# A change to a kernel

A Trainium2 kernel in raw Bass. Each change is traced through the code before it is run; then its result is given, and at the end why.

## The inputs

From the reference program:

~~~python
D_MODEL = 1024
BATCH = 1
SEQ = 2048
DEPTH = 2
DEC_BATCH = 8
DEC_SEQ = 8
PAST_LEN = 16384
PAGE_SIZE = 128
N_EVEN = (DEPTH + 1) // 2
N_ODD = DEPTH // 2
RET_HEADS = 4
RET_DK = 64
RET_DV = 128
RET_CHUNK = 64
RET_ROPE_BASE = 10000.0
RET_Q = RET_HEADS * RET_DK
RET_V = RET_HEADS * RET_DV
RWKV_HEADS = 8
RWKV_N = 64
RWKV_W = RWKV_HEADS * RWKV_N
RWKV_LORA_W = 64
RWKV_LORA_A = 64
RWKV_GN_EPS = 64e-5
SHIFT_W = 3 * RWKV_W + RWKV_LORA_W + RWKV_LORA_A
GDN_HEADS = 8
GDN_DK = 128
GDN_DV = 128
GDN_CONV = 4
GDN_CHUNK = 64
GDN_QK = GDN_HEADS * GDN_DK
GDN_VW = GDN_HEADS * GDN_DV
GDN_QKV = 2 * GDN_QK + GDN_VW
E_IN = 2 * RET_Q + 2 * RET_V + SHIFT_W + RWKV_W
E_MIX = RET_V + RWKV_W
O_IN = GDN_QKV + GDN_VW + 2 * GDN_HEADS
O_MIX = GDN_VW
NORM_EPS = 1e-6
L2_EPS = 1e-12
kernel_name = 'hybrid_retention_rwkv7_gdn_step'
~~~

The reference program's inputs, by name, type and shape:

~~~text
x_prompt: float32 [1, 2048, 1024]
x_sample: float32 [8, 8, 1024]
state_ret: float32 [1, 8, 4, 64, 128]
state_rwkv: float32 [1, 8, 8, 64, 64]
state_shift: float32 [1, 8, 1664]
state_gdn: float32 [1, 8, 8, 128, 128]
state_conv: float32 [1, 8, 3, 3072]
norm_e: float32 [1, 1024]
w_in_e: float32 [1, 1024, 3712]
rwkv_mu: float32 [1, 1664]
rwkv_w0: float32 [1, 512]
rwkv_w2: float32 [1, 64, 512]
rwkv_a0: float32 [1, 512]
rwkv_a2: float32 [1, 64, 512]
rwkv_kk: float32 [1, 512]
rwkv_ka: float32 [1, 512]
rwkv_rk: float32 [1, 8, 64]
rwkv_ln_w: float32 [1, 512]
rwkv_ln_b: float32 [1, 512]
ret_norm_w: float32 [1, 512]
w_out_e: float32 [1, 1024, 1024]
norm_o: float32 [1, 1024]
w_in_o: float32 [1, 1024, 4112]
gdn_conv_w: float32 [1, 4, 3072]
gdn_a_log: float32 [1, 8]
gdn_dt_bias: float32 [1, 8]
gdn_norm_w: float32 [1, 128]
w_out_o: float32 [1, 1024, 1024]
final_norm: float32 [1024]
~~~

## The kernel

This version passes the check below. Parts that the changes do not touch are left out, as marked.

~~~python
import concourse.bass as bass
import numpy as np
from concourse import mybir
from contextlib import ExitStack
F32 = mybir.dt.float32
F32R = mybir.dt.float32r
ALU = mybir.AluOpType
ACT = mybir.ActivationFunctionType
AXX = mybir.AxisListType.X
P = 128
D = 1024
KD = D // P
SEQ, DEC_B, DEC_T = 2048, 8, 8
# ... lines 14 to 21 left out
RH, RDK, RDV = 4, 64, 128
WH, WN = 8, 64
# ... lines 24 to 26 left out
GH, GD = 8, 128
NQ = 3 * GH
GCONV = 4
# ... lines 30 to 45 left out
def project_phase(nc, name, x, norm_row, w_in, tok_cols, ch_groups, tok_out, ch_out, first_block, zero_rows=None):
    ch_blocks = sum(ch_groups)
    cols = tok_cols + ch_blocks * P
    wide = tok_cols // D * D
    rest = tok_cols - wide
    R = 2
# ... lines 52 to 62 left out
    with ctx:
        def sb(n, shape):
            return ctx.enter_context(nc.sbuf_tensor(f"{name}_{n}", shape, F32))
        def sem(n):
            return new_semaphore(nc, sems, f"{name}_{n}")
# ... lines 68 to 71 left out
        ident = sb("ident", [P, P])
# ... lines 73 to 163 left out
        def copy_half(eng, copy, done, second, m, subs, g, what):
# ... lines 165 to 171 left out
            else:
                n = b * N if kind == "ch" else a * rest
                p0 = second * (P // 2)
# ... lines 175 to 179 left out
        def _(act):
# ... lines 181 to 194 left out
            for j in range(R):
                act.sem_inc(s_ca[j], 1)
# ... lines 197 to 215 left out
        def _(dve):
# ... lines 217 to 255 left out
            dve.sem_inc(s_tc, 1)
            dve.sem_inc(s_xn, 1)
            for j in range(R):
                dve.sem_inc(s_cv[j], 1)
# ... lines 260 to 272 left out
        def _(pe):
# ... lines 274 to 315 left out
            pe.sem_inc(s_tr, 1)
# ... lines 317 to 327 left out
def bc1(ap, n):
    shape = list(ap.shape)
    return ap.unsqueeze(1).to_broadcast([shape[0], n] + shape[1:])
LEVELS = [1 << j for j in range(7)]
def seg_tables(seg):
    t = np.arange(P)
    same = (t[:, None] // seg) == (t[None, :] // seg)
# ... lines 335 to 351 left out
def level_tables():
    t = np.arange(P)
    eye = np.eye(P, dtype=np.float32)
    off = [((t[:, None] // (2 * b) == t[None, :] // (2 * b)) & (t[:, None] // b % 2 == 1) & (t[None, :] // b % 2 == 0))
           .astype(np.float32) for b in LEVELS]
    return np.concatenate([off[0].T + eye] + [o + eye for o in off[1:]] + [eye], 1)
def first_blocks(dve, nc, IL, TT, lev, done):
    dve.drain()
    nc.vector.tensor_tensor(IL[:], IL[:], bc1(lev[:, 7 * P:8 * P], 8), ALU.add)
# ... lines 361 to 366 stand in the diff
def seq_table():
    t = np.arange(P)
    return np.stack([t // DEC_T == q for q in range(DEC_B)], 1).astype(np.float32)
def rotary_table():
    half = RDK // 2
    step = np.arange(half, dtype=np.float32) * (np.float32(1.0) / np.float32(half - 1))
    inv = np.float32(1.0) / (10000.0 ** step.astype(np.float64)).astype(np.float32)
    pos = np.concatenate([np.arange(SEQ), np.tile(PAST + np.arange(DEC_T), DEC_B), np.zeros(P - NS)]).astype(np.float32)
    ang = (pos[:, None] * inv[None, :]).astype(np.float32)
    return np.concatenate([np.cos(ang), np.sin(ang)], 1).astype(np.float32)
# ... lines 377 to 380 left out
def mix_even_phase(nc, t_in, out):
    ctx = ExitStack()
    sems = []
    with ctx:
        def sb(n, shape):
            return ctx.enter_context(nc.sbuf_tensor(f"me_{n}", shape, F32))
        def sem(n):
            return new_semaphore(nc, sems, f"me_{n}")
        tok = [sb(f"tok{j}", [P, E_TOK]) for j in range(2)]
        sh = [sb(f"sh{j}", [P, NSH, P + 1]) for j in range(2)]
        rot = [sb(f"rot{j}", [P, RDK]) for j in range(2)]
# ... lines 392 to 394 left out
        lev = sb("lev", [P, LT_COLS])
        pair = sb("pair", [P, 2])
        seqs = sb("seqs", [P, DEC_B])
# ... lines 398 to 401 left out
        ident = lev[:, 7 * P:8 * P]
        def T(name):
# ... lines 404 to 434 left out
        IL = sb("IL", [P, WH, P])
        G2T = sb("G2T", [P, WH, P])
        MG = sb("MG", [P, WH, 2, P])
        TT = sb("TT", [P, WH, 2, P])
        X = sb("X", [P, WH, P])
# ... lines 440 to 461 left out
        bk = [ctx.enter_context(nc.psum_tensor(f"me_b{j}", [P, 512], F32)) for j in range(8)]
        def heads(ap, b):
            return ap[:].rearrange("p (h c) -> p h c", c=b)
# ... lines 465 to 468 left out
        E = {n: sem(n) for n in (
            "rotated qk_turned qkT_written q_scaled k_scaled scores_ready att_written o_ready o_copied "
            "ret_delta_ready ret_state_new xs_ready lora_in lora_ready kk_raw squares_ready "
            "gates_tanh lora_tanh decays_ready exps_ready k_ready bonus_in sums_ready n2_ready factors_ready turned_ready tok_written "
            "gates_ready first_T first_turned T_written rhs_ready rhs_copied u_ready u_scaled y_ready y_copied "
            "wk_delta_ready wk_state_new centered y_squared stats_ready roots_ready rstd_ready ret_mixed mixed "
# ... lines 475 to 479 left out
        s_px = [sem(f"X{q}_ready") for q in range(2)]
        s_pxc = [sem(f"X{q}_masked") for q in range(2)]
        s_pt = [sem(f"T{q}_ready") for q in range(2)]
        s_ptc = [sem(f"T{q}_written") for q in range(2)]
# ... lines 484 to 500 left out
        class Tile:
# ... lines 502 to 504 left out
            def wait(self, name):
                self.e.wait_ge(E[name], self.n1)
            def before(self, name):
                self.e.wait_ge(E[name], self.n0)
# ... lines 509 to 526 left out
        def levels_of(t):
            return [b for b in LEVELS[1:] if b < (DEC_T if t.sample else P)]
        @block.sync
        def _(sp):
# ... lines 531 to 534 left out
            def load_x(j, row):
                sp.dma_start(x_sb[j][:], t_in["x"][bass.ds(row, P), :]).then_inc(s_x[j], 16)
# ... lines 537 to 566 left out
            for half in range(2):
                p0 = 64 * half
# ... lines 569 to 652 left out
        def _(act):
            def A(o, i, f, **kw):
                return nc.scalar.activation(o, i, f, **kw)
# ... lines 656 to 713 left out
            def level(t, k, top):
                for q in range(2):
                    act.wait_ge(s_pt[q], t.lv + (k + 1))
                    if top:
                        last_op = A(TT[:, 4 * q:4 * q + 4, 1, :], heads(bk[4 + 2 * q], P), ACT.Copy)
                    else:
                        for c in range(2):
                            last_op = A(TT[:, 4 * q + 2 * c:4 * q + 2 * c + 2].rearrange("p h w c -> p (h w c)"),
                                        bk[4 + 2 * q + c][:], ACT.Copy)
                    last_op.then_inc(s_ptc[q], 1)
# ... lines 724 to 730 left out
            def main(prev, t, nxt):
# ... lines 732 to 734 left out
                levels = levels_of(t)
# ... lines 736 to 772 left out
        def _(dve):
            def tt(o, a, b, op):
                return nc.vector.tensor_tensor(o, a, b, op)
# ... lines 776 to 779 left out
            M, AD, SU = ALU.mult, ALU.add, ALU.subtract
# ... lines 781 to 856 left out
            def ret_state(t):
                if not t.sample:
                    t.wait("ret_delta_ready")
                    for b in range(2):
                        for half in range(2):
                            p0 = 64 * half
# ... lines 863 to 891 left out
            def level(t, k, b):
                at = LEVELS.index(b) * P
                for q in range(2):
                    dve.wait_ge(s_px[q], t.lv + (k + 1))
                    tt(X[:, 4 * q:4 * q + 4, :], heads(bk[2 + q], P), bc1(lev[:, at:at + P], 4), M).then_inc(s_pxc[q], 1)
# ... lines 897 to 949 left out
            def main(prev, t, nxt):
# ... lines 951 to 986 left out
                if not t.sample:
                    t.wait("wk_delta_ready")
                    for half in range(2):
                        p0 = 64 * half
# ... lines 991 to 1017 left out
            def values(n):
# ... lines 1019 to 1023 left out
                else:
                    at = 512 + (n - WH) * RDV
# ... lines 1026 to 1029 left out
            for n in range(WH + RH):
# ... lines 1031 to 1041 left out
                if n >= WH:
                    h = n - WH
                    dve.wait_ge(s_mu, n + 1)
                    p0 = 64 * (h % 2)
# ... lines 1046 to 1054 left out
        def _(pe):
            def mm(o, l, r, start=True, stop=True):
                return nc.tensor.matmul(o, l, r, start=start, stop=stop)
            def turn(o, i):
                return nc.tensor.transpose(o, i, ident)
# ... lines 1060 to 1076 left out
            def scores(t):
                t.wait("lora_tanh")
                for h in range(RH):
                    b, p0 = h // 2, 64 * (h % 2)
# ... lines 1081 to 1097 left out
            def ret_out(t):
                v = tok[t.half]
                if t.sample:
# ... lines 1101 to 1103 left out
                    for h in range(RH):
                        b, p0 = h // 2, 64 * (h % 2)
# ... lines 1106 to 1132 left out
            def product(t, banks, side, done):
                for k in range(0, 4, 2):
                    for b in (k, k + 1):
                        for h in range(2):
                            p0 = 64 * h
# ... lines 1138 to 1141 left out
            def products(t):
# ... lines 1143 to 1152 left out
                t.wait("first_T")
# ... lines 1154 to 1156 left out
                last_op.then_inc(E["first_turned"], 1)
                t.wait("T_written")
                pe.wait_ge(s_p2c, t.four + 4)
            def level_X(t, k):
                for q in range(2):
                    if k:
                        pe.wait_ge(s_ptc[q], t.lv + k)
                    for h in range(4 * q, 4 * q + 4):
                        last_op = mm(bk[2 + q][:, h % 4 * P:(h % 4 + 1) * P], IL[:, h, :], TT[:, h, 0, :])
                    last_op.then_inc(s_px[q], 1)
            def level_T(t, k, top):
                for q in range(2):
                    pe.wait_ge(s_pxc[q], t.lv + (k + 1))
                    for h in range(4 * q, 4 * q + 4):
                        if not top:
                            o = bk[4 + 2 * q + h % 4 // 2]
                            c = h % 2 * 256
                            mm(o[:, c:c + P], TT[:, h, 1, :], X[:, h, :])
                            last_op = mm(o[:, c + P:c + 2 * P], X[:, h, :], TT[:, h, 1, :])
                        else:
                            last_op = mm(bk[4 + 2 * q][:, h % 4 * P:(h % 4 + 1) * P], X[:, h, :], TT[:, h, 1, :])
                    last_op.then_inc(s_pt[q], 1)
# ... lines 1179 to 1201 left out
            def main(prev, t, nxt):
                products(t)
                levels = levels_of(t)
                for k in range(len(levels)):
                    top = k == len(levels) - 1
# ... lines 1207 to 1225 left out
                for q in range(2):
                    pe.wait_ge(s_ptc[q], t.lv + len(levels))
                if t.sample:
                    for h in range(WH):
                        b, p0 = h // 2, 64 * (h % 2)
# ... lines 1231 to 1254 left out
                last_op.then_inc(E["u_ready"], 1)
# ... lines 1256 to 1277 left out
            for n in ("qk_turned", "lora_ready", "scores_ready", "sums_ready", "turned_ready", "o_ready", "ret_delta_ready",
                      "first_turned", "rhs_ready", "u_ready", "y_ready", "wk_delta_ready", "mix_turned", "projected"):
                pe.sem_inc(E[n], 1)
# ... lines 1281 to 1287 left out
            for h in range(WH):
                b, p0, vm = h // 2, 64 * (h % 2), vms[h % 2]
# ... lines 1290 to 1294 left out
                mm(bank[p0:p0 + 64, :], tokB[0][:, b, p0:p0 + 64], vm[:, 512:1024], start=False).then_inc(s_mu, 1)
            for h in range(RH):
                p0, vm = 64 * (h % 2), vms[h % 2]
# ... lines 1298 to 1307 left out
    same = (t[:, None] // seg == t[None, :] // seg).astype(np.float32)
    return np.concatenate([strict, incl, same - incl, same], 1)
def mix_odd_phase(nc, t_in, out):
    ctx = ExitStack()
    sems = []
    with ctx:
        def sb(n, shape):
            return ctx.enter_context(nc.sbuf_tensor(f"mo_{n}", shape, F32))
        def sem(n):
            return new_semaphore(nc, sems, f"mo_{n}")
        G, H = GH, GH
        CW = P + HALO
        tok = [sb(f"z{j}", [P, D]) for j in range(2)]
        cin = [sb(f"cin{j}", [P, NQ, CW]) for j in range(2)]
# ... lines 1322 to 1329 stand in the diff
        gw = sb("gw", [P, GD])
        fin = sb("fin", [P, D])
# ... lines 1332 to 1344 left out
        gm = sb("gm", [P, H, P])
        ED = sb("ED", [P, H, P])
# ... lines 1347 to 1353 stand in the diff
        Wd = sb("Wd", [P, H, GD])
        S = sb("S", [P, H, GD])
# ... lines 1356 to 1358 left out
        def osq(t):
            return R if t.sample else Wd
# ... lines 1361 to 1369 left out
        bk = [ctx.enter_context(nc.psum_tensor(f"mo_b{j}", [P, 512], F32)) for j in range(8)]
        def heads(ap, b):
            return ap[:].rearrange("p (h c) -> p h c", c=b)
# ... lines 1373 to 1383 left out
        s_late = [sem(f"gates_and_h{j}_loaded") for j in range(2)]
        s_pro = sem("prologue_step")
# ... lines 1386 to 1392 stand in the diff
        s_th = sem("tanh_ready")
# ... lines 1394 to 1396 left out
        s_px = [sem(f"X{q}_ready") for q in range(2)]
# ... lines 1398 to 1403 stand in the diff
        s_last = sem("last_columns_copied")
# ... lines 1405 to 1407 left out
        s_mu = sem("state_product_ready")
# ... lines 1409 to 1415 stand in the diff
            def __init__(self, eng, half, uses, n0, n1, n2, four=None, lv=None, three=None, index=None, sample=False):
                self.e, self.half, self.uses, self.n0, self.n1, self.n2 = eng, half, uses, n0, n1, n2
                self.four, self.lv, self.three, self.index, self.sample = four, lv, three, index, sample
            def wait(self, name):
                self.e.wait_ge(E[name], self.n1)
            def before(self, name):
                self.e.wait_ge(E[name], self.n0)
# ... lines 1423 to 1431 left out
        def run(eng, prep, main, tail):
            prep(fixed(eng, 1))
            main(None, fixed(eng, 1), fixed(eng, 2))
            with eng.Fori(0, PT // 2 - 1) as i:
                for k in range(2):
# ... lines 1437 to 1439 left out
                    nxt = Tile(eng, k, i + 2, v[2], v[3], v[1], three=eng.snap(3 * (2 * i + (2 + k))), index=v[1])
                    main(prev, this, nxt)
            main(fixed(eng, PT - 1), fixed(eng, PT), fixed(eng, NT))
            tail(fixed(eng, PT))
# ... lines 1444 to 1453 stand in the diff
                sp.dma_start(cin[j][:], t_in["ch_o"][:, :, bass.ds(row + (FRONT - HALO), CW)]).then_inc(s_in[j], 16)
            def load_late(j, row):
                sp.dma_start(tok[j][:], t_in["tok_o"][bass.ds(row, P), 0:D]).then_inc(s_late[j], 16)
# ... lines 1457 to 1463 stand in the diff
            load_in(1, P)
            load_late(0, 0)
            sp.dma_start(w_out[:], t_in["w_out_o"]).then_inc(s_w, 16)
# ... lines 1467 to 1470 left out
            def step(prev, conv, row):
# ... lines 1472 to 1474 left out
                sp.wait_ge(E["y_stored"], prev.n0 * 16)
# ... lines 1476 to 1481 left out
            def load_states(which):
                for h in which:
                    sp.dma_start(sg[h], t_in["gdn_s_in"][:, h]).then_inc(s_smp, 16)
# ... lines 1485 to 1503 left out
        def _(pool):
            def mul(o, a, b):
                return nc.gpsimd.tensor_tensor(o, a, b, ALU.mult)
            def lay_out(t):
# ... lines 1508 to 1517 left out
                pool.sem_inc(s_lay, 1)
            def decay_sums(t):
                t.wait("gs_ready")
                t.before("diff_ready")
                mul(gm[:], bc1(table_of(t)[:, 2 * P:3 * P], H), bc(scales[t.half].g, P)).then_inc(E["masked_g"], 1)
            def decays(t):
                tab = table_of(t)
                t.wait("decay_exp")
                mul(EDs[:], ED[:], bc1(tab[:, 0:P], H))
                pool.drain()
                mul(ED[:], ED[:], bc1(tab[:, P:2 * P], H)).then_inc(E["decays_masked"], 1)
            def values(t):
                t.wait("values_written")
                t.wait("scales_ready")
                mul(tokV[:], tokV[:], bc(scales[t.half].root[:, 8:16], GD)).then_inc(E["values_scaled"], 1)
            def prep(t):
                decay_sums(t)
                decays(t)
                values(t)
            def tail(t):
                t.wait("gates_ready")
                mul(gate[:], gate[:], bc1(gw[:], H)).then_inc(E["gates_weighted"], 1)
            def main(prev, t, nxt):
                if nxt:
                    if nxt.sample:
                        lay_out(nxt)
                    decay_sums(nxt)
                if prev:
                    tail(prev)
# ... lines 1547 to 1552 stand in the diff
            for n in ("masked_g", "decays_masked", "values_scaled", "gates_weighted"):
                pool.sem_inc(E[n], 1)
            pool.wait_ge(s_c, 16 * N_C)
            pool.wait_ge(s_pro, 7)
            run(pool, prep, main, tail)
        @block.scalar
        def _(act):
            def A(o, i, f, **kw):
                return nc.scalar.activation(o, i, f, **kw)
            def window(t, b, tap):
                if t.sample:
                    return x11[:, b, :, tap:tap + DEC_T], c[:, b, 0:NS].rearrange("p (q t) -> p q t", q=DEC_B)
# ... lines 1565 to 1576 left out
            def decays(t):
                t.wait("diff_ready")
                t.before("first_T")
                A(ED[:, 0:4, :], heads(bk[3], P), ACT.Exp)
                A(ED[:, 4:8, :], heads(bk[4], P), ACT.Exp).then_inc(E["decay_exp"], 1)
# ... lines 1582 to 1586 left out
            def squares(t):
                act.wait_ge(s_cq, t.three + 2)
                A(th[:, 0:16, :], c[:, 0:16, :], ACT.Square).then_inc(E["squares_ready"], 1)
            def roots(t):
                sc_ = scales[t.half]
                t.wait("sums_read")
                t.before2("values_scaled")
                A(sc_.root, sc_.ss, ACT.Sqrt).then_inc(E["roots_ready"], 1)
            def keys(t):
                j = t.half
                t.wait("keys_turned")
                t.before2("state_delta_ready")
                A(tokK[j][:, 0:4, :], heads(bk[7], P), ACT.Copy)
                A(tokK[j][:, 4:8, :], heads(bk[0], P), ACT.Copy).then_inc(E["keys_written"], 1)
            def values(t):
                t.wait("values_turned")
# ... lines 1603 to 1617 stand in the diff
                t.before("gates_weighted")
                t.before("mixed")
                A(gate[:].rearrange("p h c -> p (h c)"), tok[t.half][:], ACT.Tanh, scale=0.5).then_inc(E["gates_tanh"], 1)
            def head_roots(t):
                t.wait("stats_ready")
                A(rs, ms, ACT.Sqrt).then_inc(E["rms_ready"], 1)
            def turned_mix(t):
# ... lines 1625 to 1627 left out
                A(mixT[:, 4:8, :], heads(bk[4], P), ACT.Copy).then_inc(E["mixT_written"], 1)
# ... lines 1629 to 1644 left out
            def main(prev, t, nxt):
                s_ = scales[t.half]
                t.wait("qs_ready")
                t.before2("mixed")
# ... lines 1649 to 1657 stand in the diff
                    first_taps(nxt, 0)
                levels = levels_of(t)
                for k in range(len(levels)):
                    if prev and k == 1:
# ... lines 1662 to 1668 stand in the diff
                        first_taps(nxt, 1)
                    if nxt and k == 2:
# ... lines 1671 to 1683 left out
                t.wait("o_summed")
                if not t.sample:
                    t.wait("state_delta_ready")
                A(osq(t)[:], o1[t.half][:], ACT.Square).then_inc(E["o_squared"], 1)
# ... lines 1688 to 1692 left out
            act.wait_ge(s_c, 16 * N_C)
# ... lines 1694 to 1701 left out
            act.sem_inc(s_pro, 1)
# ... lines 1703 to 1705 left out
            for k in range(3):
                A(gall[:, :, 2 + k, :], bk[k][:, 0:W1].rearrange("p (n h) -> p n h", h=H), ACT.Exp)
# ... lines 1708 to 1714 stand in the diff
        @block.vector
        def _(dve):
            def tt(o, a, b, op):
                return nc.vector.tensor_tensor(o, a, b, op)
# ... lines 1719 to 1722 left out
            M, AD, SU = ALU.mult, ALU.add, ALU.subtract
# ... lines 1724 to 1727 left out
            def decay_rows(t):
# ... lines 1729 to 1731 left out
                nc.vector.tensor_copy(gs[t.half][:], gall[:, t.index].rearrange("p a b -> p a b") if isinstance(t.index, int) else
                                      gall[:, bass.ds(t.index, 1)].rearrange("p n a b -> p (n a) b")).then_inc(E["gs_ready"], 1)
# ... lines 1734 to 1746 left out
            def silu(t, k):
                dve.wait_ge(s_th, t.three + (k + 1))
                part = c[:, 8 * k:8 * k + 8, :]
                stt(part, th[:, 8 * k:8 * k + 8, :], 1.0, part, AD, M).then_inc(s_cq, 1)
            def lengths(t):
                s_ = scales[t.half]
                t.wait("sums_ready")
                ts(s_.ss, bk[2][:, 0:16], 4 * L2_EPS, None, AD, ALU.bypass).then_inc(E["sums_read"], 1)
# ... lines 1755 to 1761 left out
            def query_lengths(t):
                s_ = scales[t.half]
                t.wait("roots_ready")
                nc.vector.reciprocal(s_.rq, s_.root[:, 0:8]).then_inc(E["scales_ready"], 1)
# ... lines 1766 to 1768 left out
            def products(t):
                s_ = scales[t.half]
                t.wait("decays_masked")
                for k in range(4):
                    dve.wait_ge(s_p, t.four + (k + 1))
                    two = bk[PB[k]][:].rearrange("p (h w c) -> p h w c", h=2, w=2)
                    tt(AT[:, 2 * k:2 * k + 2, :], two[:, :, 0, :], ED[:, 2 * k:2 * k + 2, :], M)
                    for h in range(2):
# ... lines 1777 to 1783 stand in the diff
                        nc.vector.memset(gmq[:, 4 * q:4 * q + 4, :, NS:P], 0.0)
                        nc.vector.tensor_copy(gmq[:, 4 * q:4 * q + 4, :, 0:NS], bk[3 + q][:].rearrange("p (h w c) -> p h w c", h=4, w=2)).then_inc(s_ksc, 1)
                t.wait("ks_ready")
                t.wait("values_scaled")
                for h in range(H):
# ... lines 1789 to 1798 stand in the diff
                stt(gf, gf, 1.0, tok[t.half][:], AD, M).then_inc(E["gates_ready"], 1)
            def head_stats(t):
                rq = scales[t.half].rq
                dve.drain()
                t.wait("o_squared")
                nc.vector.tensor_reduce(out=ms, in_=osq(t)[:], op=AD, axis=AXX)
# ... lines 1805 to 1809 left out
                ts(ms, ms, 1.0 / GD, NORM_EPS, M, AD).then_inc(E["stats_ready"], 1)
            def mixed(t):
                o = o1[t.half]
                t.wait("rms_ready")
# ... lines 1814 to 1819 left out
                t.wait("gates_weighted")
# ... lines 1821 to 1843 left out
            def main(prev, t, nxt):
                s_ = scales[t.half]
                products(t)
                if nxt:
# ... lines 1848 to 1853 stand in the diff
                    if nxt and k == 0:
                        taps(nxt, 0, (1,))
# ... lines 1856 to 1872 left out
                t.wait("u_ready")
# ... lines 1874 to 1876 left out
                last_op.then_inc(E["w_ready"], 1)
                dve.drain()
                tt(Wd[:], Wv[:], bc(s_.edl, GD), M).then_inc(E["wd_ready"], 1)
# ... lines 1880 to 1882 left out
                t.wait("o_ready")
                t.wait("qs_scaled")
                for q in range(2):
                    last_op = tt(o1[t.half][:, 4 * q:4 * q + 4, :], o1[t.half][:, 4 * q:4 * q + 4, :], heads(bk[OB[q]], GD), AD)
                last_op.then_inc(E["o_summed"], 1)
# ... lines 1888 to 1902 left out
            dve.wait_ge(s_c, 16 * N_C)
# ... lines 1904 to 1913 left out
            dve.sem_inc(s_pro, 1)
# ... lines 1915 to 1917 left out
            tt(y, y, m, AD)
            dve.drain()
            tt(y, y, bc1(alog[:, 0:H], NT), M)
            dve.drain()
            ts(y, y, -1.0, None, M, ALU.bypass)
            ts(gall[:, :, 0, :], gall[:, :, 0, :], 0.5, 0.5, M, AD)
            dve.drain()
# ... lines 1925 to 1931 stand in the diff
            dve.sem_inc(s_pro, 1)
            run(dve, prep, main, tail)
            def values(h):
                tt(Xq[h % 2], bc1(Wd[:, h, :], DEC_B), bc(seqs[:], GD), M).then_inc(s_m, 1)
# ... lines 1936 to 1949 left out
        def _(pe):
            def mm(o, l, r, start=True, stop=True):
                return nc.tensor.matmul(o, l, r, start=start, stop=stop)
            def turn(o, i):
                return nc.tensor.transpose(o, i, ident)
            def decay_sums(t):
                t.wait("masked_g")
                for h in range(H):
                    last_op = mm(bk[3 + h // 4][:, h % 4 * P:(h % 4 + 1) * P], gm[:, h, :], table_of(t)[:, P:2 * P])
                last_op.then_inc(E["diff_ready"], 1)
            def squared_lengths(t):
                t.wait("squares_ready")
                for k in range(16):
                    last_op = mm(bk[2][:, k:k + 1], th[:, k, :], ones[:])
                last_op.then_inc(E["sums_ready"], 1)
            def turn_keys(t):
# ... lines 1966 to 1968 left out
                last_op.then_inc(E["keys_turned"], 1)
            def turn_values(t):
# ... lines 1971 to 1973 left out
                last_op.then_inc(E["values_turned"], 1)
            def products(t):
                t.wait("keys_written")
                t.wait("sums_read")
# ... lines 1978 to 1982 left out
                t.wait("values_written")
# ... lines 1984 to 1994 left out
                for which, base, name in ((1, KB, "ks_ready"), (0, QB, "qs_ready")):
                    for h in range(H):
                        o = bk[base[h // 4]][:, h % 4 * P:(h % 4 + 1) * P]
                        if t.sample:
                            last_op = mm(o, gmq[:, h, which, :], ident)
                        else:
                            last_op = mm(o, c[:, 8 * which + h, :], S[:, h, :])
# ... lines 2002 to 2031 stand in the diff
                for k in range(KD):
                    last_op = turn(bk[3 + k // 4][:, k % 4 * P:(k % 4 + 1) * P], mix[:, k * P:(k + 1) * P])
                last_op.then_inc(E["mix_turned"], 1)
            def project(t, quarter):
                q, first = quarter // 2, quarter % 2 * (KD // 2)
                if quarter == 0:
# ... lines 2038 to 2041 left out
                if quarter == 3:
                    last_op.then_inc(E["projected"], 1)
            def prep(t):
# ... lines 2045 to 2047 left out
                t.wait("decay_exp")
                turn_values(t)
            def main(prev, t, nxt):
# ... lines 2051 to 2060 stand in the diff
                        decay_sums(nxt)
                    if nxt and k == 1:
                        nxt.wait("decay_exp")
                    if prev and k == 1:
                        turn_mix(prev)
                for q in range(2):
                    pe.wait_ge(s_ptc[q], t.lv + len(levels))
                t.wait("rhs_ready")
# ... lines 2069 to 2075 stand in the diff
                    turn_keys(nxt)
                t.wait("w_ready")
                for h in range(H):
                    last_op = mm(bk[OB[h // 4]][:, h % 4 * P:(h % 4 + 1) * P], AT[:, h, :], Wv[:, h, :])
                last_op.then_inc(E["o_ready"], 1)
                if not t.sample:
                    t.wait("wd_ready")
                    if nxt:
                        nxt.wait("sums_read")
# ... lines 2085 to 2088 left out
                    turn_values(nxt)
            def tail(t):
# ... lines 2091 to 2097 stand in the diff
            pe.wait_ge(s_pro, 4)
            tp, tsm = tabs["prompt"], tabs["sample"]
            WP = PT * H
            gp_, gs_ = gall[:, 0:PT, 1, :], gall[:, PT, 1, :]
            for k, at in enumerate((P, 2 * P, 3 * P)):
                mm(bk[k][:, 0:WP], tp[:, at:at + P], gp_)
                mm(bk[k][:, WP:WP + H], tsm[:, at:at + P], gs_)
# ... lines 2105 to 2126 left out
    mix_even_phase(nc, t_in, dict(out, h=t_in["h"]))
# ... lines 2128 to 2131 left out
def host_layout(a):
# ... lines 2133 to 2142 left out
    return dict(
# ... lines 2144 to 2148 left out
        par_e=np.concatenate([per_channel(a[n][0].reshape(-1)) for n in
                              ("rwkv_mu", "rwkv_w0", "rwkv_a0", "rwkv_ka", "rwkv_kk", "rwkv_rk")], 1),
        rows_e=row(np.concatenate([a["ret_norm_w"][0], a["rwkv_ln_w"][0], a["rwkv_ln_b"][0]])),
        lora=np.concatenate([a["rwkv_w2"][0], a["rwkv_a2"][0]], 0),
# ... lines 2153 to 2155 left out
        cw=a["gdn_conv_w"][0].reshape(GCONV, NQ, P).transpose(2, 0, 1),
        gw=row(a["gdn_norm_w"][0]), alog=row(np.concatenate([a["gdn_a_log"][0], a["gdn_dt_bias"][0]])),
# ... lines 2158 to 2164 stand in the diff
            gdn_s=(P, GH, DEC_B, GD), conv_s=(P, NQ, DEC_B, HALO))
def kernel(**inputs):
# ... lines 2167 to 2170 left out
    t_in = {k[3:]: nc.dram_tensor(k, v.shape, F32, kind="ExternalInput").ap() for k, v in arrays.items()}
    t_in.update({k: nc.dram_tensor(f"scratch_{k}", s, F32, kind="Internal").ap() for k, s in SCRATCH.items()})
# ... lines 2173 to 2189 left out
~~~

## The check

Each version is built for the chip and then run in the instruction-level simulator with its race detector on. The run must end, and the outputs must be finite and agree with the reference within bounds. A version can fail by a data race, a semaphore race, a deadlock, NaN or inf, wrong values, a read of memory that it has not written, or a refusal by the build. The simulator fills memory that was never written with NaN and refuses most reads of bytes that still belong to an earlier tile.

## Change 1, to the kernel above

~~~diff
--- before.py
+++ after.py
@@ -361,6 +361,13 @@
     dve.drain()
     nc.vector.tensor_tensor(TT[:, :, 1, :], IL[:], bc1(lev[:, 0:P], 8), ALU.mult).then_inc(done, 1)
 LT_COLS = 8 * P
+Q = 32
+def block_tables():
+    t = np.arange(Q)
+    eye = np.eye(Q, dtype=np.float32)
+    off = [((t[:, None] // (2 * b) == t[None, :] // (2 * b)) & (t[:, None] // b % 2 == 1) & (t[None, :] // b % 2 == 0))
+           .astype(np.float32) for b in LEVELS[:5]]
+    return np.tile(np.concatenate([off[0].T + eye] + [o + eye for o in off[1:]] + [eye], 1), (P // Q, 1))
 def pair_table():
     p = np.arange(P)
     return np.stack([p < 64, p >= 64], 1).astype(np.float32)
@@ -1322,8 +1329,9 @@
         h_sb = [sb(f"h{j}", [P, D]) for j in range(2)]
         w_out = sb("w_out", [P, KD, D])
         tabs = {"prompt": sb("tab_p", [P, 4 * P]), "sample": sb("tab_s", [P, 4 * P])}
-        lev = sb("lev", [P, LT_COLS])
-        ident = lev[:, 7 * P:8 * P]
+        blocks = sb("blocks", [P, 6, Q])
+        ident_sb = sb("ident", [P, P])
+        ident = ident_sb[:]
         seqs = sb("seqs", [P, DEC_B])
         ones = sb("ones", [P, 1])
         cw = sb("cw", [P, GCONV, NQ])
@@ -1347,7 +1355,12 @@
         EDs = sb("EDs", [P, H, P])
         AT = sb("AT", [P, H, P])
         IL = sb("IL", [P, H, P])
-        TT = sb("TT", [P, H, 2, P])
+        ILc = sb("ILc", [P, H, Q])
+        TA = sb("TA", [P, H, 2, Q])
+        XA = sb("XA", [P, H, Q])
+        TB = sb("TB", [P, H, 2 * Q])
+        X64 = sb("X64", [P, H, 2 * Q])
+        TF = sb("TF", [P, H, P])
         X = sb("X", [P, H, P])
         R = sb("R", [P, H, GD])
         Wv = sb("Wv", [P, H, GD])
@@ -1386,7 +1399,7 @@
         E = {n: sem(n) for n in (
             "masked_g diff_ready decay_exp decays_masked squares_ready sums_ready sums_read roots_ready scales_ready "
             "keys_turned keys_written values_turned values_written values_scaled gates_tanh gates_ready gates_weighted ks_ready rhs_ready qs_ready qs_scaled "
-            "first_T first_turned T_written u_ready w_ready wd_ready o_ready o_summed o_squared stats_ready rms_ready "
+            "first_T diagonals_copied u_ready w_ready wd_ready o_ready o_summed o_squared stats_ready rms_ready "
             "state_delta_ready state_new mixed mix_turned mixT_written projected h_ready h_squared y_ready y_stored gs_ready").split()}
         s_tap = sem("first_tap_ready")
         s_conv = sem("convolved")
@@ -1398,6 +1411,8 @@
         s_pxc = [sem(f"X{q}_masked") for q in range(2)]
         s_pt = [sem(f"T{q}_ready") for q in range(2)]
         s_ptc = [sem(f"T{q}_written") for q in range(2)]
+        s_pass = sem("waits_passed")
+        s_low = [sem(f"low{q}_written") for q in range(2)]
         s_so = sem("states_stored")
         s_smp = sem("sample_loaded")
         s_lay = sem("sequences_laid_out")
@@ -1409,7 +1424,7 @@
         s_mc = sem("state_product_added")
         block = ctx.enter_context(nc.Block())
         NL = len(LEVELS) - 1
-        XB, TB = (7, 0), ((1, 2), (5, 6))
+        XB, YB = (7, 0), (1, 5)
         PB, KB, QB = (7, 0, 1, 5), (3, 4), (2, 6)
         OB = (1, 5)
         class Tile:
@@ -1444,10 +1459,10 @@
             main(None, fixed(eng, NT), None)
             tail(fixed(eng, NT))
         def levels_of(t):
-            return [b for b in LEVELS[1:] if b < (DEC_T if t.sample else P)]
+            return [b for b in LEVELS[1:] if b >= Q or b < (DEC_T if t.sample else P)]
         def table_of(t):
             return tabs["sample" if t.sample else "prompt"]
-        N_C = 10
+        N_C = 11
         @block.sync
         def _(sp):
             def load_in(j, row):
@@ -1457,7 +1472,7 @@
                 sp.dma_start(h_sb[j][:], t_in["h"][bass.ds(row, P), :]).then_inc(s_late[j], 16)
             for dst, src in ((ba[:], t_in["tok_o"][:, D:D + 2 * H].rearrange("(n p) c -> p n c", p=P)),
                              (tabs["prompt"][:], t_in["tab_op"]), (tabs["sample"][:], t_in["tab_os"]), (alog[:], t_in["alog"]),
-                             (seqs[:], t_in["seqs"]), (cw[:], t_in["cw"]), (lev[:], t_in["lev"]), (gw[:], t_in["gw"]),
+                             (seqs[:], t_in["seqs"]), (cw[:], t_in["cw"]), (blocks[:], t_in["blocks"].rearrange("p (n c) -> p n c", c=Q)), (ident, t_in["ident"]), (gw[:], t_in["gw"]),
                              (fin[:], t_in["fin"]), (halo[:], t_in["conv_s_in"])):
                 sp.dma_start(dst, src).then_inc(s_c, 16)
             load_in(0, 0)
@@ -1547,6 +1562,8 @@
                 if nxt:
                     decays(nxt)
                     values(nxt)
+            nc.gpsimd.memset(TF[:], 0.0)
+            nc.gpsimd.memset(TB[:], 0.0)
             nc.gpsimd.memset(eps[:], NORM_EPS)
             nc.gpsimd.memset(ones[:], 1.0)
             nc.gpsimd.memset(S[:], 0.0).then_inc(s_pro, 1)
@@ -1603,15 +1620,18 @@
                 t.before("rhs_ready")
                 A(tokV[:, 0:4, :], heads(bk[3], P), ACT.Copy, scale=0.5)
                 A(tokV[:, 4:8, :], heads(bk[4], P), ACT.Copy, scale=0.5).then_inc(E["values_written"], 1)
-            def level(t, k, top):
+            def level(t, k, b):
                 for q in range(2):
+                    hs = slice(4 * q, 4 * q + 4)
                     act.wait_ge(s_pt[q], t.lv + (k + 1))
-                    if top:
-                        last_op = A(TT[:, 4 * q:4 * q + 4, 1, :], heads(bk[TB[q][0]], P), ACT.Copy)
+                    if b < Q:
+                        last_op = A(TA[:, hs].rearrange("p h w c -> p (h w c)"), bk[YB[q]][:, 0:8 * Q], ACT.Copy)
+                    elif b == Q:
+                        for p0 in (2 * Q, 0):
+                            last_op = A(TF[p0:p0 + Q, hs, p0 + Q:p0 + 2 * Q],
+                                        bk[YB[q]][p0:p0 + Q, 0:4 * Q].rearrange("p (h c) -> p h c", c=Q), ACT.Copy)
                     else:
-                        for e in range(2):
-                            last_op = A(TT[:, 4 * q + 2 * e:4 * q + 2 * e + 2].rearrange("p h w c -> p (h w c)"),
-                                        bk[TB[q][e]][:], ACT.Copy)
+                        last_op = A(TF[0:2 * Q, hs, 2 * Q:P], bk[YB[q]][0:2 * Q, 0:8 * Q].rearrange("p (h c) -> p h c", c=2 * Q), ACT.Copy)
                     last_op.then_inc(s_ptc[q], 1)
             def gates(t):
                 t.late_loaded()
@@ -1649,9 +1669,6 @@
                 for h in range(H):
                     last_op = A(o1[t.half][:, h, :], bk[QB[h // 4]][:, h % 4 * P:(h % 4 + 1) * P], ACT.Copy, scale=s_.egc[:, h:h + 1])
                 last_op.then_inc(E["qs_scaled"], 1)
-                t.wait("first_turned")
-                A(TT[:, 0:4, 0, :], heads(bk[XB[0]], P), ACT.Copy)
-                A(TT[:, 4:8, 0, :], heads(bk[XB[1]], P), ACT.Copy).then_inc(E["T_written"], 1)
                 if prev:
                     gates(prev)
                 if nxt:
@@ -1662,7 +1679,7 @@
                         head_roots(prev)
                     if prev and k == 2:
                         turned_mix(prev)
-                    level(t, k, k == len(levels) - 1)
+                    level(t, k, levels[k])
                     if nxt and k == 0:
                         decays(nxt)
                     if nxt and k == 1:
@@ -1708,7 +1725,7 @@
             A(gseq[:].rearrange("p h q -> p (h q)"), bk[3][:, 0:H * DEC_B], ACT.Exp)
             act.drain()
             act.sem_inc(s_pro, 1)
-            for n in ("gates_tanh", "decay_exp", "squares_ready", "roots_ready", "keys_written", "values_written", "qs_scaled", "T_written",
+            for n in ("gates_tanh", "decay_exp", "squares_ready", "roots_ready", "keys_written", "values_written", "qs_scaled",
                       "o_squared", "rms_ready", "mixT_written", "h_squared"):
                 act.sem_inc(E[n], 1)
             run(act, prep, main, tail)
@@ -1777,7 +1794,14 @@
                         a = 2 * k + h
                         last_op = stt(IL[:, a, :], two[:, h, 1, :], s_.nbR2[:, a:a + 1], EDs[:, a, :], M, M)
                     last_op.then_inc(s_pc, 1)
-                first_blocks(dve, nc, IL, TT, lev, E["first_T"])
+                dve.drain()
+                for g in range(4):
+                    at = slice(g * Q, (g + 1) * Q)
+                    tt(ILc[at], IL[at, :, at], bc1(blocks[at, 5, :], H), AD)
+                dve.drain()
+                tt(TA[:, :, 1, :], ILc[:], bc1(blocks[:, 0, :], H), M)
+                dve.drain()
+                nc.vector.transpose(TA[:, :, 0, :], TA[:, :, 1, :]).then_inc(E["first_T"], 1)
                 if t.sample:
                     for q in range(2):
                         dve.wait_ge(s_ks, q + 1)
@@ -1789,10 +1813,30 @@
                     last_op = stt(R[:, h, :], bk[KB[h // 4]][:, h % 4 * P:(h % 4 + 1) * P], s_.negc[:, h:h + 1], tokV[:, h, :], M, AD)
                 last_op.then_inc(E["rhs_ready"], 1)
             def level(t, k, b):
-                at = LEVELS.index(b) * P
                 for q in range(2):
+                    hs = slice(4 * q, 4 * q + 4)
                     dve.wait_ge(s_px[q], t.lv + (k + 1))
-                    tt(X[:, 4 * q:4 * q + 4, :], heads(bk[XB[q]], P), bc1(lev[:, at:at + P], 4), M).then_inc(s_pxc[q], 1)
+                    if b < Q:
+                        px = bk[XB[q]][:, 0:4 * Q].rearrange("p (h c) -> p h c", c=Q)
+                        tt(XA[:, hs], px, bc1(blocks[:, LEVELS.index(b), :], 4), M).then_inc(s_pxc[q], 1)
+                    elif b == Q:
+                        px = bk[XB[q]][:, 0:4 * Q].rearrange("p (h c) -> p h c", c=Q)
+                        nc.vector.tensor_copy(XA[:, hs], px).then_inc(s_pxc[q], 1)
+                    else:
+                        px = bk[XB[q]][2 * Q:P, 0:8 * Q].rearrange("p (h c) -> p h c", c=2 * Q)
+                        nc.vector.tensor_copy(X64[2 * Q:P, hs], px).then_inc(s_pxc[q], 1)
+            def diagonals(t):
+                for g in range(4):
+                    at = slice(g * Q, (g + 1) * Q)
+                    if g < 2:
+                        nc.vector.tensor_copy(TB[at, :, at], TA[at, :, 0, :])
+                    last_op = nc.vector.tensor_copy(TF[at, :, at], TA[at, :, 1, :])
+                last_op.then_inc(E["diagonals_copied"], 1)
+            def low_blocks(t, k):
+                for q in range(2):
+                    dve.wait_ge(s_pt[q], t.lv + (k + 1))
+                    nc.vector.tensor_copy(TB[Q:2 * Q, 4 * q:4 * q + 4, 0:Q],
+                                          bk[YB[q]][Q:2 * Q, 0:4 * Q].rearrange("p (h c) -> p h c", c=Q)).then_inc(s_low[q], 1)
             def gates(t):
                 gf = gate[:].rearrange("p h c -> p (h c)")
                 t.wait("gates_tanh")
@@ -1848,6 +1892,9 @@
                     decay_rows(nxt)
                 for k, b in enumerate(levels_of(t)):
                     level(t, k, b)
+                    if b == Q:
+                        diagonals(t)
+                        low_blocks(t, k)
                     if prev and k == 0:
                         head_stats(prev)
                         gates(prev)
@@ -1925,7 +1972,7 @@
             tt(gseq[:], bc(gall[:, PT, 1, :], DEC_B), bc1(seqs[:], H), M)
             dve.drain()
             dve.sem_inc(s_pro, 1)
-            for n in ("gs_ready", "gates_ready", "sums_read", "scales_ready", "first_T", "rhs_ready", "w_ready", "wd_ready", "o_summed",
+            for n in ("gs_ready", "gates_ready", "sums_read", "scales_ready", "first_T", "diagonals_copied", "rhs_ready", "w_ready", "wd_ready", "o_summed",
                       "state_new", "stats_ready", "mixed", "h_ready", "y_ready"):
                 dve.sem_inc(E[n], 1)
             dve.wait_ge(s_pro, 6)
@@ -2002,30 +2049,50 @@
                     last_op.then_inc(E[name], 1)
                 t.wait("first_T")
                 pe.wait_ge(s_pc, t.four + 4)
-                for h in range(H):
-                    last_op = turn(bk[XB[h // 4]][:, h % 4 * P:(h % 4 + 1) * P], TT[:, h, 1, :])
-                last_op.then_inc(E["first_turned"], 1)
-                t.wait("T_written")
-            def level_X(t, k):
+            def quarter(g):
+                return slice(g * Q, (g + 1) * Q)
+            def level_X(t, k, b):
+                if b == 2 * Q:
+                    t.wait("diagonals_copied")
                 for q in range(2):
                     if k:
                         pe.wait_ge(s_ptc[q], t.lv + k)
+                    if b == 2 * Q:
+                        pe.wait_ge(s_low[q], t.n0)
+                    pe.sem_inc(s_pass, 1)
                     for h in range(4 * q, 4 * q + 4):
-                        last_op = mm(bk[XB[q]][:, h % 4 * P:(h % 4 + 1) * P], IL[:, h, :], TT[:, h, 0, :])
+                        e = h % 4
+                        if b < Q:
+                            for g in range(4):
+                                at = quarter(g)
+                                last_op = mm(bk[XB[q]][at, e * Q:(e + 1) * Q], ILc[at, h, :], TA[at, h, 0, :])
+                        elif b == Q:
+                            for g in (0, 2):
+                                at, to = quarter(g), quarter(g + 1)
+                                last_op = mm(bk[XB[q]][to, e * Q:(e + 1) * Q], IL[at, h, to], TA[at, h, 0, :])
+                        else:
+                            last_op = mm(bk[XB[q]][2 * Q:P, e * 2 * Q:(e + 1) * 2 * Q], IL[0:2 * Q, h, 2 * Q:P], TB[0:2 * Q, h, :])
                     last_op.then_inc(s_px[q], 1)
-            def level_T(t, k, top):
-                if k == 0:
-                    t.wait("qs_scaled")
+            def level_T(t, k, b):
                 for q in range(2):
                     pe.wait_ge(s_pxc[q], t.lv + (k + 1))
+                    pe.sem_inc(s_pass, 1)
                     for h in range(4 * q, 4 * q + 4):
-                        if not top:
-                            o = bk[TB[q][h % 4 // 2]]
-                            at = h % 2 * 256
-                            mm(o[:, at:at + P], TT[:, h, 1, :], X[:, h, :])
-                            last_op = mm(o[:, at + P:at + 2 * P], X[:, h, :], TT[:, h, 1, :])
+                        e = h % 4
+                        if b < Q:
+                            for g in range(4):
+                                at = quarter(g)
+                                mm(bk[YB[q]][at, e * 2 * Q:e * 2 * Q + Q], TA[at, h, 1, :], XA[at, h, :])
+                            for g in range(4):
+                                at = quarter(g)
+                                last_op = mm(bk[YB[q]][at, e * 2 * Q + Q:(e + 1) * 2 * Q], XA[at, h, :], TA[at, h, 1, :])
+                        elif b == Q:
+                            cols = slice(e * Q, (e + 1) * Q)
+                            mm(bk[YB[q]][quarter(1), cols], TA[quarter(1), h, 1, :], XA[quarter(1), h, :])
+                            mm(bk[YB[q]][quarter(2), cols], XA[quarter(3), h, :], TA[quarter(3), h, 1, :])
+                            last_op = mm(bk[YB[q]][quarter(0), cols], XA[quarter(1), h, :], TA[quarter(1), h, 1, :])
                         else:
-                            last_op = mm(bk[TB[q][0]][:, h % 4 * P:(h % 4 + 1) * P], X[:, h, :], TT[:, h, 1, :])
+                            last_op = mm(bk[YB[q]][0:2 * Q, e * 2 * Q:(e + 1) * 2 * Q], X64[2 * Q:P, h, :], TF[2 * Q:P, h, 2 * Q:P])
                     last_op.then_inc(s_pt[q], 1)
             def turn_mix(t):
                 t.wait("mixed")
@@ -2051,10 +2118,10 @@
                 products(t)
                 levels = levels_of(t)
                 for k in range(len(levels)):
-                    level_X(t, k)
+                    level_X(t, k, levels[k])
                     if prev and k >= 2:
                         project(prev, k - 2)
-                    level_T(t, k, k == len(levels) - 1)
+                    level_T(t, k, levels[k])
                     if k == 0 and (prev or nxt):
                         t.wait("rhs_ready")
                     if nxt and k == 0:
@@ -2069,7 +2136,7 @@
                 if prev:
                     prev.wait("h_ready")
                 for h in range(H):
-                    last_op = mm(bk[3 + h // 4][:, h % 4 * P:(h % 4 + 1) * P], TT[:, h, 1, :], R[:, h, :])
+                    last_op = mm(bk[3 + h // 4][:, h % 4 * P:(h % 4 + 1) * P], TF[:, h, :], R[:, h, :])
                 last_op.then_inc(E["u_ready"], 1)
                 if nxt:
                     squared_lengths(nxt)
@@ -2091,7 +2158,7 @@
                 turn_mix(t)
                 for quarter in range(4):
                     project(t, quarter)
-            for n in ("diff_ready", "sums_ready", "keys_turned", "values_turned", "ks_ready", "qs_ready", "first_turned", "u_ready", "o_ready",
+            for n in ("diff_ready", "sums_ready", "keys_turned", "values_turned", "ks_ready", "qs_ready", "u_ready", "o_ready",
                       "state_delta_ready", "mix_turned", "projected"):
                 pe.sem_inc(E[n], 1)
             pe.wait_ge(s_c, 16 * N_C)
@@ -2158,7 +2225,7 @@
         conv_s_in=a["state_conv"][0].reshape(DEC_B, HALO, NQ, P).transpose(3, 2, 0, 1),
         gdn_s_in=a["state_gdn"][0].transpose(2, 1, 0, 3),
         tab_e=even_tables(P), tab_s=even_tables(DEC_T), tab_op=odd_tables(P), tab_os=odd_tables(DEC_T),
-        lev=level_tables(), pair=pair_table(), seqs=seq_table(), rot=rotary_table())
+        lev=level_tables(), blocks=block_tables(), ident=np.eye(P, dtype=np.float32), pair=pair_table(), seqs=seq_table(), rot=rotary_table())
 SCRATCH = dict(tok_e=(COLS, E_TOK), ch_e=(P, NSH, FRONT + COLS), tok_o=(COLS, O_TOK), ch_o=(P, NQ, FRONT + COLS), h=(ROWS, D))
 OUTS = dict(y=(COLS, D), ret_p=(P, 2, RDV), rwkv_p=(P, 4, WN), shift_p=(P, NSH), gdn_p=(P, GH, GD), conv_p=(P, NQ, HALO),
             ret_s0=(P, DEC_B, RDV), ret_s1=(P, DEC_B, RDV), rwkv_s=(P, 4, DEC_B, WN), shift_s=(P, NSH, DEC_B),
~~~

### Trace

1. Inventory, in diff order.
 - `Q = 32`, `block_tables()`: a [128, 192] table.
 - Odd phase: `lev` becomes `blocks` [P,6,32] and `ident_sb`; `TT` becomes `ILc, TA, XA, TB, X64, TF`.
 - Semaphores: `first_turned` and `T_written` go; `diagonals_copied`, `s_pass`, `s_low[2]` come.
 - Banks: `XB=(7,0)` stays, `YB=(1,5)` replaces ((1,2),(5,6)).
 - `levels_of` adds 32 and 64 for the sample tile; `N_C` 11; constant loads.
 - Pool: memsets of `TF`, `TB`. ACT: `level` and the removed T copies. DVE: first blocks, `level`, `diagonals`, `low_blocks`. PE: `level_X`, `level_T`, u product. Host: `blocks`, `ident`.

2. Tables and loads. `LEVELS[:5]` is 1,2,4,8,16, so blocks 0..4 are masks and 5 is the identity: 6·32 = 192 columns, tiled four times to 128 rows. Loads before: ba, two tabs, alog, seqs, cw, lev, gw, fin, halo = 10. Swapping lev for blocks and ident gives 11, which matches `N_C = 11`.

3. Space. Removed per partition: 4096 (`lev`) + 8192 (`TT`) = 12288. Added: 768+512+1024+2048+1024+2048+2048+4096 = 13568. Growth is 1280 bytes; other allocations are left out, so no total can be formed. Semaphores grow by two, net.

4. First blocks on DVE. After `dve.drain()`, four adds give `ILc[at] = IL[at, :, at] + eye`. Both SBUF inputs start in the same quadrant, shapes [32,8,32]. A drain, then `TA[:, :, 1, :]`, another drain, then `nc.vector.transpose(TA[:, :, 0, :], TA[:, :, 1, :])`. The Trainium skill says the Vector transpose handles independent 32×32 blocks, and that is what is wanted: each quadrant and head is its own block. The strided 3-D fp32 view is the least familiar form here; no printed rule rejects it. The increment of `first_T` sits on the transpose, behind drains covering `IL`, `ILc` and `TA`.

5. Algebra. IL is the transpose of N, and T is in slot 0, its transpose in slot 1. For b<32, `ILc.T @ TA0` is (I+N)T; the mask keeps the off block plus eye; `TA1.T @ XA` is T·X and `XA.T @ TA1` its transpose. Is the missing eye in the full `IL` harmful? At b=32 and b=64 only off-diagonal parts are read (`IL[at, h, to]`, `IL[0:2 * Q, h, 2 * Q:P]`), so the eye is not needed.
 At b=32, X lands in quadrants 1 and 3 as N10·T0 and N32·T2. Quadrant 1 of YB receives T10, quadrant 2 receives T32 transposed, quadrant 0 T10 transposed. ACT places the latter two at `TF[64:96, :, 96:128]` and `TF[0:32, :, 32:64]`; DVE places T10 at `TB[32:64, :, 0:32]`.
 At b=64, N(hi,lo)·TB goes to partitions 64..127, and `X64.T @ TF[hi,hi]` gives the upper right of the transposed inverse. Correct for the prompt.

6. Sample tile. Levels are 2, 4, 32, 64. Would stale prompt values remain in `TF`? The last two levels always rewrite the same blocks, and their sample values are zero because the decays are masked by sequence. Its `prev` and `nxt` are None, so `project(prev, k - 2)` never runs there. Counts run lv+1..lv+4, on the last tile, so nothing later depends on six.

7. Uninitialised bytes? At b=32 DVE copies all 128 partitions of XB columns 0..127; quadrants 0 and 2 were last written at the previous small level, so they are finite and unused. `X64` is read only at 64..127, which DVE writes. The zero corners of `TF` and `TB` come from Pool memsets ahead of the S memset that increments `s_pro`; DVE waits `s_pro` 6 before its run, and ACT reaches `TF` only through DVE and PE.

8. PE operand positions. K=32 tiles start at 0,32,64,96, which the skill's TensorE page allows for rows and columns. Do different row tiles strike one bank × quadrant together? For b<32, row g writes quadrant g. At b=32 X: row 0 to 1, row 2 to 3. T: row 1 to 1, row 3 to 2, row 1 to 0. No quadrant is shared by two rows in a level, and `s_ptc`/`s_pxc` waits separate levels. The PSUM page's measured collision is per bank × quadrant, so this holds.

9. ACT and DVE on YB at b=32. ACT reads quadrants 2 and 0; `low_blocks` reads quadrant 1 at possibly the same time. Quadrants differ, which the PSUM page describes as clean. PE next writes YB in level 64's `level_T`, after `s_ptc[q]` and `pe.wait_ge(s_low[q], t.n0)`. Is n0 the right count? The loop's nxt has n0=v[2] with index v[1], so n0 is the 1-based tile number; `s_low` has no initial increment: tile 1 waits 1, tile 9 waits 9, tile 17 waits 17. `diagonals_copied` has an initial increment and uses n1: tile 1 waits 2.

10. `diagonals` against ACT's TA write of the prior level. DVE passed `s_px[q]` for this level, both q; PE raised it after waiting `s_ptc[q]` for the prior level. The read is ordered. The next TA write is DVE's own, after the next tile's `s_p`, hence after PE's reads.

11. Deadlock? DVE at b=32 signals both `s_pxc`, copies, then waits `s_pt`. PE's `level_T` needs only `s_pxc`; level 64 needs `s_low` and `diagonals_copied`, which need nothing later. ACT needs only `s_pt`. `s_pass` has no waiter. No cycle.

12. Removed waits. `qs_scaled` in `level_T` protected banks 2 and 6, no longer written there. Later writers, such as `squared_lengths` into bank 2, come after `s_ptc` from ACT, whose queue is FIFO and runs the qs copies first. ACT's `first_turned` wait also ordered it after PE reads of `c`; `t.wait("qs_ready")` still covers those. Banks 7, 0, 1, 5 are free at level 0 by `s_pc` at four+4. `rhs_ready` still guards 3 and 4.

13. WAR on the others: `XA`, `X64`, `TF`, `TB` are rewritten only after an `s_px` or `s_pt` that follows PE's last read in order. The u product reads `TF` after final `s_ptc` and after `diagonals_copied`.

14. Weighing. No fault follows from the printed lines. The riskiest new access is DVE's read of quadrant 1 of YB beside ACT and before PE's rewrite; the `s_low` wait closes the latter. Residual doubts are the transpose's operand form and the unseen space total. The forecast is that it passes.

Verdict before the run: it passes the check (chance of passing: 77 in 100).

### Result

The version passed the check. It also gave the right result on a Trainium2 chip.

## Why change 1 passed

A near version failed with a data race:

~~~text
RaceCondition: Serialization hazard (Pool instruction with Q7 core 2 reading SBUF partitions 32-47 then Pool instruction with Q7 core 0 reading SBUF partitions 32-47): the earlier instruction is Pool instruction #303 and engine Pool is only synchronized with Pool instructions through #302 when the current instruction issues; two Q7 cores both reading, or both writing, the same 16 SBUF partitions at the same time can corrupt data and hang the Pool engine (seen on trn2 hardware). Make the Pool engine wait for the earlier instruction's completion before it issues the current one.
Earlier instruction:
[cut]
~~~

From that version to this one (the hunks that bear on the fault; 2 others are left out):

~~~diff
--- before.py
+++ after.py
@@ -1550,14 +1550,4 @@
                 decays(t)
                 values(t)
-            def diagonals(t):
-                levels = levels_of(t)
-                for q in range(2):
-                    pool.wait_ge(s_ptc[q], t.lv + (len(levels) - 2))
-                pool.sem_inc(s_pass, 1)
-                for g in range(4):
-                    nc.gpsimd.tensor_copy(TF[g * Q:(g + 1) * Q, :, g * Q:(g + 1) * Q], TA[g * Q:(g + 1) * Q, :, 1, :])
-                for g in range(2):
-                    last_op = nc.gpsimd.tensor_copy(TB[g * Q:(g + 1) * Q, :, g * Q:(g + 1) * Q], TA[g * Q:(g + 1) * Q, :, 0, :])
-                last_op.then_inc(E["diagonals_copied"], 1)
             def tail(t):
                 t.wait("gates_ready")
@@ -1572,6 +1562,4 @@
                 if nxt:
                     decays(nxt)
-                diagonals(t)
-                if nxt:
                     values(nxt)
             nc.gpsimd.memset(TF[:], 0.0)
@@ -1838,4 +1826,11 @@
                         px = bk[XB[q]][2 * Q:P, 0:8 * Q].rearrange("p (h c) -> p h c", c=2 * Q)
                         nc.vector.tensor_copy(X64[2 * Q:P, hs], px).then_inc(s_pxc[q], 1)
+            def diagonals(t):
+                for g in range(4):
+                    at = slice(g * Q, (g + 1) * Q)
+                    if g < 2:
+                        nc.vector.tensor_copy(TB[at, :, at], TA[at, :, 0, :])
+                    last_op = nc.vector.tensor_copy(TF[at, :, at], TA[at, :, 1, :])
+                last_op.then_inc(E["diagonals_copied"], 1)
             def low_blocks(t, k):
                 for q in range(2):
@@ -1899,4 +1894,5 @@
                     level(t, k, b)
                     if b == Q:
+                        diagonals(t)
                         low_blocks(t, k)
                     if prev and k == 0:
~~~

The place most easily broken is the copying of the diagonal blocks into `TF` and `TB`, quadrant by quadrant, because the engine doing it matters. In the near version Pool did it: right after `decays(nxt)`, whose `mul` calls span all 128 partitions, `diagonals(t)` issued `nc.gpsimd.tensor_copy(TF[g * Q:(g + 1) * Q, ...], TA[...])`. At g = 1 the operand starts at partition 32, so Q7 core 0 reads partitions 32-47, which core 2 reads in an instruction starting at 0. The message reports exactly these cores; the pair is likely the last `mul` of `decays` and the g = 1 copy, since its names are cut. The wait on `s_ptc` follows ACT's writes and does not wait for Pool's own `mul`.

The deciding rule is the message's: two Q7 cores must not both read the same 16 partitions unless Pool waits for the earlier instruction. The Trainium skill's GPSIMD page gives the background, that consecutive Pool instructions are no barrier between cores.

Here `diagonals` runs on DVE through `nc.vector.tensor_copy`, after `level(t, k, b)` has waited `s_px[q]` for both q, hence after ACT's last `TA` write. PE's `t.wait("diagonals_copied")` orders the level 64 reads.

The trace in hindsight. In step 10 both `s_px` waits put the diagonal copies after ACT's last `TA` write, and step 13 covers the rewriting of `TF` and `TB`. The byte sums recount: 12288 removed, 13568 added, 1280 growth; 10 loads became 11. Step 9 leaned on left-out lines for the values behind `n0` in the loop, and step 6 on table contents only partly printed. The trace never asked how Pool's cores map to quadrant starts, which is what the near version broke; here the copies are not on Pool. The result settles the doubts about the transpose form and the space total.

To carry over. When quadrant-sized copies starting at partition 32, 64 or 96 are placed on Pool next to full-width Pool work, count the Q7 cores from each operand's start partition and look for a wait or an explicit drain on Pool that covers the earlier Pool instruction.
